# A change to a kernel

A Trainium2 kernel in raw Bass. Each change is traced through the code before it is run; then its result is given, and at the end why.

## The inputs

From the reference program:

~~~python
D_MODEL = 1024
BATCH = 1
SEQ = 256
DEPTH = 2
ATT_HEADS = 8
ATT_HEAD_DIM = 64
ATT_V_DIM = 2 * ATT_HEAD_DIM
ROPE_DIM = ATT_HEAD_DIM // 4
ROPE_THETA = 500000.0
Q_BLOCK = 128
SSM_INNER = 2 * D_MODEL
SSM_HEAD_DIM = 64
SSM_HEADS = SSM_INNER // SSM_HEAD_DIM
SSM_GROUPS = 8
SSM_STATE = 128
SSM_CONV = 5
SSM_CHUNK = 128
DT_MIN = 0.001
DT_MAX = 0.1
PEER_HEADS = 8
PEER_KEYS = 128
PEER_EXPERTS = PEER_KEYS * PEER_KEYS
PEER_KEY_DIM = 256
PEER_HALF = PEER_KEY_DIM // 2
PEER_TOPK = 16
PEER_BLOCK = 128
RMS_EPS = 1e-6
Q_COLS = ATT_HEADS * 2 * ATT_HEAD_DIM
K_COLS = ATT_HEADS * 2 * ATT_HEAD_DIM
V_COLS = ATT_HEADS * ATT_V_DIM
Z_COLS = SSM_INNER
XBC_COLS = SSM_INNER + 2 * SSM_GROUPS * SSM_STATE
DT_COLS = 2 * SSM_HEADS
GATE_COLS = 2 * D_MODEL
IN_COLS = Q_COLS + K_COLS + V_COLS + Z_COLS + XBC_COLS + DT_COLS + GATE_COLS
kernel_name = "hybrid_diffattn_ssd_peer_encoder"
~~~

The reference program's inputs, by name, type and shape:

~~~text
x: float32 [1, 256, 1024]
positions: int32 [1, 256]
norm1_g: float32 [2, 1024]
w_in: float32 [2, 1024, 11328]
gate_b: float32 [2, 2048]
diff_lam: float32 [2, 4, 64]
subln_g: float32 [2, 128]
w_att_br: float32 [2, 1024, 1024]
conv_w: float32 [2, 5, 4096]
conv_b: float32 [2, 4096]
dt_bias: float32 [2, 2, 32]
a_log: float32 [2, 2, 32]
d_skip: float32 [2, 32]
ssm_norm_g: float32 [2, 2048]
w_ssm_br: float32 [2, 2048, 1024]
w_out: float32 [2, 1024, 1024]
norm2_g: float32 [2, 1024]
peer_wq: float32 [2, 1024, 2048]
peer_keys: float32 [2, 8, 2, 128, 128]
peer_u: float32 [2, 16384, 1024]
peer_v: float32 [2, 16384, 1024]
final_g: float32 [1024]
~~~

## The kernel

This version passes the check below. Parts that the changes do not touch are left out, as marked.

~~~python
import math
from contextlib import ExitStack
import numpy as np
import concourse.bass as bass
from concourse import mybir
F32 = mybir.dt.float32
U32 = mybir.dt.uint32
I32 = mybir.dt.int32
ALU = mybir.AluOpType
ACT = mybir.ActivationFunctionType
AX = mybir.AxisListType
DEPTH, SEQ, DM = 2, 256, 1024
P = 128
TB = SEQ // P
KD = DM // P
HEADS, HD, VD = 8, 64, 128
ROPE = HD // 4
THETA = 500000.0
INNER, SH, SP_, GROUPS, STATE, CONV = 2048, 32, 64, 8, 128, 5
HPG = SH // GROUPS
XT = INNER // P
NXBC = (INNER + 2 * GROUPS * STATE) // P
PH, PK, TOPK = 8, 128, 16
EXPERTS = PK * PK
SLOTS = PH * TOPK
EPS = 1e-6
NEG = -3.0e38
C_QK, C_V, C_XBC, C_GATT, C_GSSM, C_SSM, C_OUT, C_WQ, CHUNKS = 0, 4, 6, 14, 22, 24, 28, 30, 34
C_Z, C_ATT = (16, 17, 19, 21), (18, 20)
BESIDE = [[("z", 3), ("a", 0)], [("a", 1)], [("z", 4), ("z", 5)], [("a", 2)], [("a", 3), ("z", 6)], [("z", 7)],
# ... lines 31 to 38 stand in the diff
PARTS = [(0, 0, 1), (0, 1, 1), (0, 2, 2), (0, 4, 2), (0, 6, 2), (1, 0, 2), (1, 2, 2), (1, 4, 2), (1, 6, 2)]
DIAG = (0, 3, 4, 5)
PARAM_SIZES = [("n1g", KD), ("n2g", KD), ("sng", XT), ("cw", NXBC * CONV), ("cb", NXBC), ("gb", 2 * KD),
               ("sub", 1), ("dsk", XT), ("dtb", 2 * SH), ("alog", 2 * SH), ("lam", 4 * HD), ("laminit", 1), ("row0", 1)]
PARAM = {}
FILL = {f: M_NORM2 + i for i, f in enumerate(ROUTE_FILLS)}
QUERY_SLOT = {f[1:]: i % 2 for i, f in enumerate(f for f in ROUTE_FILLS if f[0] == "q")}
def unit_tiles(t0, b):
    return 2 if b == 0 and t0 < 4 else 4
# ... lines 48 to 54 left out
HB = P // 2
CONST_SIZES = [("ident", P), ("tri_le", P), ("tri_ge", P), ("ones", P), ("blocks", HB), ("sign", 1), ("iota", TOPK), ("freq", 1)]
# ... lines 57 to 59 left out
    CONST[_n] = (_at, _at + _s)
    _at += _s
NCONST = _at
PAIR = 2
RING_PAIRS = 5
RING = PAIR * RING_PAIRS
BLOCK_PAIRS = SLOTS // PAIR
LAYER_PAIRS = TB * BLOCK_PAIRS
TAIL = LAYER_PAIRS - 2
LAYER_STEPS = TAIL + PAIR * 2
def tail_index(m, s):
    return PAIR * (m - TAIL) + s
def pair_steps(m):
    return [(m + 1, range(PAIR))] if m < TAIL else [(TAIL + tail_index(m, s) + 1, range(s, s + 1)) for s in range(PAIR)]
LOG_TERMS = [1.0 / (2 * k + 1) for k in range(8, 0, -1)]
class Count:
    def __init__(self, sem, per_layer):
        self.sem, self.per_layer = sem, per_layer
    def at(self, layer, n):
        return layer * self.per_layer + n
class Steps:
    def __init__(self, eng, count, layer):
        self.eng, self.count, self.layer, self.n = eng, count, layer, 0
    def do(self, ins):
        self.n += 1
        ins.then_inc(self.count.sem, 1)
    def wait(self):
        self.eng.wait_ge(self.count.sem, self.count.at(self.layer, self.n))
def bc(ap, axis, n):
    shape = list(ap.shape)
    shape.insert(axis, n)
    return ap.unsqueeze(axis).broadcast_to(shape)
def encoder_kernel(nc, x, positions, consts, params, w_stream, w_dt, keys_t, norm2_rows, final_row,
                   peer_uv, out):
    with ExitStack() as ctx:
# ... lines 95 to 97 left out
        def place(at, name, shape, dt=F32):
# ... lines 99 to 104 left out
        x_tok = fixed("x_tok", [P, TB, DM])
        hT = fixed("hT", [P, KD, SEQ])
# ... lines 107 to 114 left out
        rstd = fixed("rstd", [P, TB])
# ... lines 116 to 133 left out
        ident, tri_le, tri_ge, ones = const("ident"), const("tri_le"), const("tri_ge"), const("ones")
        arena = base[0]
        at = arena
        xbc, at = place(at, "xbc", [P, NXBC, SEQ])
        qk, at = place(at, "qk", [P, 2 * HEADS, SEQ])
        x_tm, _ = place(at - 2 * HEADS * SEQ * 4, "x_tm", [P, TB, INNER])
        attT, _ = place(at, "attT", [P, KD, SEQ])
        low, _ = place(at + KD * SEQ * 4, "low", [P, 2 * P])
        v_tok, at = place(at + KD * SEQ * 4, "v_tok", [P, TB, DM])
        zT, at = place(at, "zT", [P, XT, SEQ])
        partner, _ = place(at - XT * SEQ * 4, "partner", [P, 2 * HEADS, SEQ])
        gateT, at = place(at, "gateT", [P, 2 * KD, SEQ])
        temps = at
        m_mat, at = place(at, "m_mat", [P, 2, 6, HPG, P])
        cbm, at = place(at, "cbm", [P, 2, 4, P])
        fbuf, at = place(at, "fbuf", [P, 3, HPG, TB, P])
        dt_v, at = place(at, "dt_v", [P, TB, 2 * SH])
        a_v, at = place(at, "a_v", [P, TB, 2 * SH])
        f_col, at = place(at, "f_col", [P, TB, 2 * SH])
        off_b, at = place(at, "off_b", [P, 2 * SH])
        sp, at2 = place(temps + 16384, "sp", [P, 6, TB * 2 * SH])
        c_tmp, at2 = place(at2, "c_tmp", [P, 2, 2, SEQ])
        xn, _ = place(temps, "xn", [P, TB, DM])
# ... lines 157 to 161 left out
        r_bc, _ = place(temps + 8192, "r_bc", [P, SEQ])
        trig, _ = place(temps + 9216, "trig", [P, 4, SEQ])
        pos_i, _ = place(temps + 8192, "pos_i", [P, SEQ], I32)
        o_view = fbuf[:, 0:2].rearrange("p n r b l -> p (n r b l)").rearrange("p (b h e) -> p b h e", b=TB, h=HEADS)
        cs_rows, _ = place(temps + 20480, "cs_rows", [P, TB, P])
        at = arena
        pair_a, at = place(at, "ring_a", [P, PAIR, 2 * DM])
        wq3, at = place(at, "wq3", [P, 4096])
        pair_c, _ = place(at, "ring_c", [P, PAIR, 2 * DM])
        wq0, at = place(at, "wq0", [P, 4096])
        pair_d, _ = place(at, "ring_d", [P, PAIR, 2 * DM])
        out1, at = place(at, "out1", [P, 4096])
        wq2, at = place(at, "wq2", [P, 4096])
        pair_f, at = place(at, "ring_f", [P, PAIR, 2 * DM])
        pair_w = w_ring[:, 0, :].rearrange("p (s n) -> p s n", s=PAIR)
        ring = [pair_a, pair_w, pair_d, pair_f, pair_c]
        h2, at = place(at, "h2", [P, TB, DM])
        sc, at = place(at, "sc", [P, 5, 4, PK])
        qryT, at = place(at, "qryT", [P, 2, 4, P])
        keys, at = place(at, "keys", [P, 2 * PH, PK])
        g2row, at = place(at, "g2row", [P, DM])
        eq, _ = place(at, "eq", [P, 2, TOPK, TOPK])
        cand, at = place(at, "cand", [P, 2, TOPK, TOPK])
        vals, at = place(at, "vals", [P, 4, TOPK])
        idxs, at = place(at, "idxs", [P, 4, TOPK], U32)
        best, at = place(at, "best", [P, 2, TOPK])
        posn, at = place(at, "posn", [P, 2, TOPK], U32)
        idxf, at = place(at, "idxf", [P, 4, TOPK])
        ab_u, at = place(at, "ab_u", [P, 2, 2 * TOPK], U32)
        ab_f, at = place(at, "ab_f", [P, 2, 2 * TOPK])
        selv, at = place(at, "selv", [P, 2, 2 * TOPK])
        ex_i, at = place(at, "ex_i", [P, TB, SLOTS], U32)
        gsum, at = place(at, "gsum", [P, TB, PH])
        gate_w, at = place(at, "gate_w", [P, TB, PH, TOPK])
        act_u, at = place(at, "act_u", [P, TB, SLOTS])
        gel, at = place(at, "gel", [P, TB, SLOTS])
        wgt, at = place(at, "wgt", [P, TB, SLOTS])
        diag, at = place(at, "diag", [P, 2 * PAIR, HB])
        bank = [ctx.enter_context(nc.psum_tensor(f"bank{i}", [P, 512], F32)) for i in range(8)]
        def two(b):
            return bank[b][:].rearrange("p (j t) -> p j t", j=2)
        def once(name):
            return ctx.enter_context(nc.semaphore(name))
        def sem(name, per_layer):
            return Count(once(name), per_layer)
# ... lines 207 to 227 left out
        xn_ready = sem("xn_ready", 3)
        bank_full = sem("bank_full", FILLS)
        bank_empty = sem("bank_empty", FILLS)
# ... lines 231 to 256 left out
        mix_empty = sem("mix_empty", 4 + 4 + 4)
# ... lines 258 to 275 left out
        yrms_ready = sem("yrms_ready", 1)
        m_scaled = sem("m_scaled", GROUPS)
        peer_loaded = sem("peer_loaded", 32)
# ... lines 279 to 284 stand in the diff
        tail_row = [sem(f"tail_row{i}", 16) for i in range(2 * PAIR)]
        early_full = sem("early_full", 2)
        early_empty = sem("early_empty", 2)
# ... lines 288 to 293 left out
        pair_used = sem("pair_used", LAYER_STEPS)
        dve_step = sem("dve_step", DVE_STEPS)
# ... lines 296 to 305 left out
        def _(sync):
            for b in range(TB):
                sync.dma_start(x_tok[:, b, :], x[0, b * P:(b + 1) * P, :]).then_inc(x_loaded[b], 16)
            sync.dma_start(cst[:], consts).then_inc(cst_loaded, 16)
            sync.dma_start(par_all[:], params.rearrange("l p n -> p l n")).then_inc(par_loaded, 16)
            for L in range(DEPTH):
                for c in range(RINGED):
# ... lines 313 to 315 left out
                    if L > 0 and c == 0:
                        sync.wait_ge(pair_used.sem, pair_used.at(L - 1, TAIL + PAIR))
                    if n == 1:
                        sync.dma_start(pos_i[:], positions.broadcast_to([P, SEQ])).then_inc(pos_loaded, 16)
# ... lines 320 to 332 left out
            sync.dma_start(out[0, 0:P, :], h2[:, 0, :]).then_inc(stored, 16)
            sync.wait_ge(out_ready, 1)
            sync.dma_start(out[0, P:SEQ, :], h2[:, 1, :]).then_inc(stored, 16)
            sync.wait_ge(stored, 32)
        @block.tensor
        def _(pe):
            def wait(sig, n, L):
                pe.wait_ge(sig.sem, sig.at(L, n))
            pe.wait_ge(cst_loaded, 16)
            for L in range(DEPTH):
# ... lines 343 to 347 left out
                def turn_normed():
                    wait(xn_ready, 1, L)
# ... lines 350 to 369 left out
                def half(c, u, m, emptied=None):
# ... lines 371 to 508 left out
                wait(bank_empty, M_ATT + 4, L)
# ... lines 510 to 544 left out
                wait(bank_empty, M_GSSM + 4, L)
                wait(mix_empty, 4, L)
# ... lines 547 to 549 left out
                def out_product(b, c, ks):
                    w = (w_ring[:, ring_slot(C_OUT), :] if c == 0 else out1[:]).rearrange("p (k n) -> p k n", k=KD)
                    for k in ks:
                        ins = pe.matmul(bank[4 + 2 * b + c][:], gateT[:, k, b * P:(b + 1) * P], w[:, k, :],
                                        start=(k == 0), stop=(k == KD - 1))
                        if k == 0 and b == c:
                            ins.then_inc(chunk_freed.sem, 1)
                    if ks[-1] == KD - 1:
                        ins.then_inc(mix_full.sem, 1)
                def route_bank(f):
# ... lines 560 to 585 stand in the diff
                    to = route_bank(f)
                    wait(bank_empty, FILL["q", t0, b] + 1, L)
                    for j in range(unit_tiles(t0, b)):
                        ins = pe.matmul(to[:, j * PK:(j + 1) * PK], qryT[:, QUERY_SLOT[t0, b], j, :], keys[:, t0 + j, :],
                                        start=True, stop=True)
# ... lines 591 to 617 stand in the diff
                    pe.wait_ge(mix_empty.sem, mix_empty.at(L, 10 + 2 * b))
                    for k in range(BLOCK_PAIRS):
                        m = BLOCK_PAIRS * b + k
                        for n_step, slots in pair_steps(m):
                            pe.wait_ge(diag_ready.sem, diag_ready.at(L, n_step))
                            for s in slots:
                                for n in range(2):
                                    for half_of in range(2):
                                        tokens = slice(half_of * HB, (half_of + 1) * HB)
                                        ins = pe.matmul(bank[b0 + half_of][n * HB:(n + 1) * HB, :],
                                                        diag[tokens, PAIR * (m % 2) + s, :],
                                                        ring[m % RING_PAIRS][tokens, s, DM + n * 512:DM + (n + 1) * 512],
                                                        start=(k == 0 and s == 0), stop=True, skip_group_check=True)
                            ins.then_inc(pair_used.sem, 1)
                        if m == 0:
                            key_scores(0, 1)
                            pe.wait_ge(wq2_loaded.sem, wq2_loaded.at(L, 16))
                            pe.wait_ge(wq3_loaded.sem, wq3_loaded.at(L, 16))
                        for t0, qb, tiles in LATE:
                            if m in tiles:
                                j = tiles.index(m)
                                query_tiles(t0, qb, range(j, j + 1))
                            if m == tiles[3] + 1:
                                key_scores(t0, qb)
                        if m == BLOCK_PAIRS + 16 and L + 1 < DEPTH:
                            wait(early_normed, 1, L)
                            wait(bank_empty, FILLS, L)
# ... lines 645 to 650 left out
        def _(act):
            def wait(sig, n, L):
                act.wait_ge(sig.sem, sig.at(L, n))
            def squares(u, L, b0, b1):
                for b in range(b0, b1):
                    ins = act.activation(xn[:, b, :], x_tok[:, b, :], ACT.Square, accum_out=ssq[:, b:b + 1])
                ins.then_inc(sq_done.sem, 1)
                wait(ms_ready, u + 1, L)
                act.activation(rms[:, b0:b1], rms[:, b0:b1], ACT.Sqrt).then_inc(rms_ready.sem, 1)
            def gained(m0, gain, L):
                param = param_of(L)
                cols = slice(0 if L == 0 else P, SEQ)
                for j in range(4):
                    wait(bank_full, m0 + j + 1, L)
                    for k in (2 * j, 2 * j + 1):
                        ins = act.activation(hT[:, k, cols], two(j)[:, k % 2, cols], ACT.Copy, scale=param(gain, k, 1))
                    ins.then_inc(bank_empty.sem, 1)
            act.wait_ge(root_set, 1)
            act.activation(warm[:], warm[:], ACT.Sqrt)
            for L in range(DEPTH):
                param = param_of(L)
                if L == 0:
                    act.wait_ge(x_loaded[0], 16)
                    act.activation(xn[:, 0, :], x_tok[:, 0, :], ACT.Square, accum_out=ssq[:, 0:1]).then_inc(sq_done.sem, 1)
# ... lines 675 to 682 left out
                act.activation(aneg[:], param("alog"), ACT.Exp).then_inc(alog_exp.sem, 1)
# ... lines 684 to 688 left out
                for i in range(8):
                    wait(bank_full, M_QK + i + 1, L)
                    act.activation(qk[:, 2 * i:2 * i + 2, :], two(i % 2), ACT.Copy).then_inc(bank_empty.sem, 1)
                def values(i):
                    c, b = divmod(i, 2)
                    wait(bank_full, M_V + i + 1, L)
                    act.activation(v_tok[:, b, c * 512:(c + 1) * 512], bank[i % 2][:], ACT.Copy).then_inc(bank_empty.sem, 1)
# ... lines 696 to 698 left out
                act.activation(lam2[:], lam2[:], ACT.Exp).then_inc(lam_exp.sem, 1)
# ... lines 700 to 752 left out
                for j in range(4):
                    wait(bank_full, M_ATT + j + 1, L)
                    act.activation(attT[:, 2 * j:2 * j + 2, :], two(4 + j), ACT.Copy, scale=subg[:, 0:1])\
                        .then_inc(bank_empty.sem, 1)
                def aside(m):
# ... lines 758 to 761 left out
                    wait(bank_full, m + 1, L)
                    act.activation(zT[:, 2 * i:2 * i + 2, :], two(i % 2), ACT.Silu).then_inc(bank_empty.sem, 1)
                def block_exps(g, ts):
                    for t in ts:
                        wait(diff_ready, 4 * g + t + 1, L)
                        act.activation(m_mat[:, g % 2, DIAG[t]], m_mat[:, g % 2, DIAG[t]], ACT.Exp).then_inc(dec_exp.sem, 1)
# ... lines 768 to 815 left out
                act.dma_start(keys[:], keys_t[L].rearrange("p (t k) -> p t k", k=PK))\
                    .then_inc(peer_loaded.sem, 16)
# ... lines 818 to 839 stand in the diff
                                   bank[f % 4][:, 0:n * PK].rearrange("p (t k) -> p t k", k=PK), ACT.Copy)\
                        .then_inc(bank_empty.sem, 1)
                def gate_exp(p):
# ... lines 843 to 849 stand in the diff
                    m = BLOCK_PAIRS * b + j // PAIR
                    gates = gate_w[:, b].rearrange("p h k -> p (h k)")
                    for n_step, slots in pair_steps(m):
# ... lines 853 to 858 left out
                        for s in slots:
                            ins = act.activation(wgt[:, b, j + s:j + s + 1], gel[:, b, j + s:j + s + 1], ACT.Copy,
                                                 scale=gates[:, j + s:j + s + 1])
                        ins.then_inc(wgt_ready.sem, 1)
                        act.wait_ge(wgt_ready.sem, wgt_ready.at(L, n_step))
                        if m >= 2:
                            act.wait_ge(pair_used.sem, pair_used.at(L, m - 1))
                        for s in slots:
                            ins = act.activation(diag[:, PAIR * (m % 2) + s, :], const("blocks"), ACT.Copy,
                                                 scale=wgt[:, b, j + s:j + s + 1])
# ... lines 869 to 883 stand in the diff
                        m = BLOCK_PAIRS * b + h0 * TOPK // PAIR + i
                        weigh(p, i)
                        if m == BLOCK_PAIRS + 6:
                            if L + 1 == DEPTH:
                                act.dma_start(g2row[:], final_row.broadcast_to([P, DM])).then_inc(peer_loaded.sem, 16)
                            act.wait_ge(x_ready.sem, x_ready.at(L, TB))
                            act.activation(xn[:, 0, :], x_tok[:, 0, :], ACT.Square, accum_out=ssq[:, 0:1]).then_inc(sq_done.sem, 1)
# ... lines 891 to 893 left out
                        if m == BLOCK_PAIRS + 20 and L + 1 < DEPTH:
                            next_param = param_of(L + 1)
                            for k in range(KD):
                                if k % 4 == 0:
                                    wait(early_full, k // 4 + 1, L)
                                ins = act.activation(hT[:, k, 0:P], bank[k // 4][:, k % 4 * P:(k % 4 + 1) * P], ACT.Copy,
                                                     scale=next_param("n1g", k, 1))
                                if k % 4 == 3:
                                    ins.then_inc(early_empty.sem, 1)
                        if m == LAYER_PAIRS - 1:
# ... lines 904 to 911 stand in the diff
                            if m == tiles[3] + 1:
                                query_out(t0, qb)
                            if m == tiles[3] + 2:
                                scores_out(t0, qb)
            act.wait_ge(x_ready.sem, x_ready.at(DEPTH, 1))
            squares(0, DEPTH, 1, TB)
        @block.vector
        def _(dve):
            def wait(sig, n, L):
                dve.wait_ge(sig.sem, sig.at(L, n))
# ... lines 922 to 951 left out
            for L in range(DEPTH):
                param = param_of(L)
                st = Steps(dve, dve_step, L)
                def step(ins):
                    st.do(ins)
                    st.wait()
# ... lines 958 to 973 left out
                ins.then_inc(xn_ready.sem, 1)
# ... lines 975 to 1121 left out
                def skip_and_gate(g):
# ... lines 1123 to 1128 left out
                    wait(bank_empty, M_Z + g + 1, L)
# ... lines 1130 to 1158 left out
                wait(bank_empty, M_NORM2, L)
                step(dve.reciprocal(r_bc[:], r_bc[:]))
                step(dve.tensor_tensor(gateT[:, KD:2 * KD, :], gateT[:, KD:2 * KD, :], bc(r_bc[:], 1, KD), ALU.mult))
                for i in range(4):
# ... lines 1163 to 1165 left out
                    dve.tensor_tensor(g, g, s_tmp[:, 0:2, :], ALU.add).then_inc(mix_empty.sem, 1)
                    wait(mix_empty, 4 + i + 1, L)
                def add_half(b, c):
                    n = 8 + 2 * b + c + 1
                    dve.wait_ge(mix_full.sem, mix_full.at(L, n))
                    xs = x_tok[:, b, c * 512:(c + 1) * 512]
                    dve.tensor_tensor(xs, bank[4 + 2 * b + c][:], xs, ALU.add).then_inc(mix_empty.sem, 1)
                def norm(b, meanwhile=lambda: None):
                    root(1 + b, b, b + 1, meanwhile)
                    if b == 0:
# ... lines 1176 to 1183 stand in the diff
                    n, t0 = nh * TOPK, 2 * h0
                    c, j0 = score_slot(t0 // 4 * 4, b), t0 % 4
                    top = range(2 * nh)
                    heads = range(nh)
                    wait(bank_empty, FILL["s", t0, b] + 1, L)
# ... lines 1189 to 1268 left out
                    st.do(dve.scalar_tensor_tensor(out=selv[:, 0, 0:n], in0=selv[:, 0, 0:n], scalar=float(PK),
                                                   in1=selv[:, 1, 0:n], op0=ALU.mult, op1=ALU.add))
                    yield
                    st.wait()
                    dve.tensor_scalar(ex_i[:, b, slots], selv[:, 0, 0:n], param("row0"), None, ALU.add)\
# ... lines 1274 to 1307 stand in the diff
                    for t in range(2):
                        ins = dve.max(vals[:, t, n], sc[:, 0, t, :])
                    step(ins)
                    for t in range(2):
                        dve.max_index(idxs[:, t, n], vals[:, t, n], sc[:, 0, t, :])
                    step(dve.tensor_tensor(cand[:, 0], bc(vals[:, 0, :], 2, TOPK), bc(vals[:, 1, :], 1, TOPK), ALU.add))
# ... lines 1314 to 1334 left out
                    dve.tensor_scalar(ex_i[:, 0, n], selv[:, 0, n], param("row0"), None, ALU.add)\
                        .then_inc(experts_ready.sem, 1)
                def softmax(p):
                    b, h0, nh = PARTS[p]
                    g = gate_w[:, b, h0:h0 + nh, :]
                    dve.wait_ge(best_exp.sem, best_exp.at(L, p + 1))
                    step(dve.tensor_reduce(gsum[:, b, h0:h0 + nh], g, AX.X, ALU.add))
                    step(dve.reciprocal(gsum[:, b, h0:h0 + nh], gsum[:, b, h0:h0 + nh]))
                    dve.tensor_tensor(g, g, bc(gsum[:, b, h0:h0 + nh], 2, TOPK), ALU.mult)\
                        .then_inc(gate_ready.sem, 1)
                def dots(m):
                    b, k = divmod(m, BLOCK_PAIRS)
                    q, turn = m % RING_PAIRS, m // RING_PAIRS + L * len(range(m % RING_PAIRS, TAIL, RING_PAIRS))
                    if m in (0, BLOCK_PAIRS):
                        wait(xn_ready, 2 + b, L)
                    if m < TAIL:
                        dve.wait_ge(gathered[q], 32 * (turn + 1))
                    for s in range(PAIR):
                        if m >= TAIL:
                            wait(tail_row[tail_index(m, s)], 16, L)
                        row = ring[q][:, s, 0:DM]
                        ins = dve.scalar_tensor_tensor(out=row, in0=row, scalar=1.0, in1=h2[:, b, :],
                                                       op0=ALU.mult, op1=ALU.mult,
                                                       accum_out=act_u[:, b, PAIR * k + s:PAIR * k + s + 1])
                        if m >= TAIL or s == PAIR - 1:
                            ins.then_inc(dots_done.sem, 1)
                def take_block(b):
                    dve.wait_ge(pair_used.sem, pair_used.at(L, BLOCK_PAIRS if b == 0 else LAYER_STEPS))
                    for half_of in range(2):
                        tokens = slice(half_of * HB, (half_of + 1) * HB)
                        for n in range(2):
                            xs = x_tok[tokens, b, n * 512:(n + 1) * 512]
# ... lines 1367 to 1384 stand in the diff
                        m = BLOCK_PAIRS * b + h0 * TOPK // PAIR + i
                        dots(m)
                        if m in begun_at:
                            ahead = route(begun_at[m])
                        for _ in range(5 if m < 4 else 4 if m < 13 else 2):
                            next(ahead, None)
                        if i == pairs - (3 if nh == 2 else 2) and p + 1 < len(PARTS):
                            softmax(p + 1)
                        if b == 1 and h0 == 0 and i == 2:
                            take_block(0)
                        if m == BLOCK_PAIRS + 8:
                            wait(sq_done, 4, L)
                            dve.tensor_scalar(rms[:, 0:1], ssq[:, 0:1], 1.0 / DM, EPS, ALU.mult, ALU.add).then_inc(ms_ready.sem, 1)
# ... lines 1398 to 1411 left out
            dve.tensor_scalar(rms[:, 1:2], ssq[:, 1:2], 1.0 / DM, EPS, ALU.mult, ALU.add).then_inc(ms_ready.sem, 1)
            dve.wait_ge(rms_ready.sem, rms_ready.at(DEPTH, 1))
            dve.reciprocal(rstd[:, 1:2], rms[:, 1:2]).then_inc(fin_step, 1)
# ... lines 1415 to 1419 left out
        def _(pool):
            def wait(sig, n, L):
                pool.wait_ge(sig.sem, sig.at(L, n))
            for L in range(DEPTH):
                wait(xn_ready, 1, L)
                pool.memset(partner[:], 0.0).then_inc(partner_clear.sem, 1)
                wait(partner_clear, 1, L)
                for i in range(4):
                    wait(bank_empty, M_QK + 2 * i + 2, L)
# ... lines 1429 to 1436 left out
                wait(bank_full, M_ATT + 4, L)
# ... lines 1438 to 1443 left out
                for n in range(F_UNITS):
# ... lines 1445 to 1452 left out
                    slot, _ = unit(L, g, d)
                    pool.dma_start(fbuf[:, slot].rearrange("p r b l -> p (r b l)"),
                                   rows_dram[L:L + 1, row:row + HPG, :].rearrange("o r t -> o (r t)")
                                   .broadcast_to([P, HPG * TB * P])).then_inc(f_loaded[slot], 16)
                for g in range(2, GROUPS):
# ... lines 1458 to 1464 stand in the diff
                        m = BLOCK_PAIRS * b + h0 * TOPK // PAIR + i
                        q = m % RING_PAIRS
                        if m == TOPK // 2 // PAIR:
                            pool.wait_ge(experts_ready.sem, experts_ready.at(L, 1))
                        if m == 1:
                            pool.wait_ge(mix_full.sem, mix_full.at(L, 11))
                        if m == 2:
                            pool.wait_ge(mix_full.sem, mix_full.at(L, 12))
                        if m == 4:
                            pool.wait_ge(bank_full.sem, bank_full.at(L, FILL["q", 0, 1] + 1))
                        if m >= RING_PAIRS:
# ... lines 1476 to 1485 stand in the diff
def _features(v):
    return v.reshape(DEPTH, -1, P).transpose(0, 2, 1)
def _rows(v):
    return np.broadcast_to(v.reshape(DEPTH, 1, -1), (DEPTH, P, v[0].size))
def _constants():
# ... lines 1491 to 1498 left out
    half = ROPE // 2
# ... lines 1500 to 1509 left out
def kernel(x, positions, norm1_g, w_in, gate_b, diff_lam, subln_g, w_att_br, conv_w, conv_b, dt_bias, a_log, d_skip,
# ... lines 1511 to 1528 left out
    row0 = np.array([[l * EXPERTS] for l in range(DEPTH)], np.float32)
# ... lines 1530 to 1546 left out
    ins, maps = [], {}
# ... lines 1548 to 1555 left out
~~~

## The check

Each version is built for the chip and then run in the instruction-level simulator with its race detector on. The run must end, and the outputs must be finite and agree with the reference within bounds. A version can fail by a data race, a semaphore race, a deadlock, NaN or inf, wrong values, a read of memory that it has not written, or a refusal by the build. The simulator fills memory that was never written with NaN and refuses most reads of bytes that still belong to an earlier tile. The race detector takes semaphore waits and drains, with what follows from them, as order. Queue order serves between TensorE's matmuls and transposes, except in the row-tile case below; on another engine it does not order a compute instruction's write after an earlier compute instruction's read, whatever the distance. It also counts as data races, when nothing orders them, two engines on one PSUM bank and 32-partition quadrant, reads included; two matmuls from different row tiles of one tiling mode into one bank and quadrant; and two Pool instructions in which different Q7 cores both read or both write the same 16 partitions, the cores being counted from each operand's start partition. A wait on an engine's compute instruction covers its earlier compute instructions. Most reads of SBUF or PSUM bytes last written under another tensor's name are refused, padding included.

## Change 1, to the kernel above

~~~diff
--- before.py
+++ after.py
@@ -31,8 +31,8 @@
           [("g", 0), ("g", 1)], [("g", 2)]]
 RINGED = 30
 M_QK, M_V, M_XBC, M_GATT, M_ATT, M_Z, M_GSSM, M_NORM2, FILLS = 4, 12, 16, 32, 36, 40, 48, 52, 74
-ROUTE_FILLS = [("t", 0, 0), ("t", 1, 0), ("q", 0, 0), ("s", 0, 0), ("q", 2, 0), ("s", 2, 0), ("t", 0, 1), ("t", 1, 1),
-               ("q", 0, 1), ("s", 0, 1), ("q", 4, 0), ("s", 4, 0), ("q", 8, 0), ("s", 8, 0), ("q", 12, 0), ("s", 12, 0),
+ROUTE_FILLS = [("t", 0, 0), ("t", 1, 0), ("q", 0, 0), ("s", 0, 0), ("t", 0, 1), ("t", 1, 1), ("q", 0, 1), ("q", 2, 0),
+               ("s", 2, 0), ("s", 0, 1), ("q", 4, 0), ("s", 4, 0), ("q", 8, 0), ("s", 8, 0), ("q", 12, 0), ("s", 12, 0),
                ("q", 4, 1), ("s", 4, 1), ("q", 8, 1), ("s", 8, 1), ("q", 12, 1), ("s", 12, 1)]
 LATE = [(4, 0, (0, 1, 2, 3)), (8, 0, (5, 7, 9, 11)), (12, 0, (15, 17, 19, 21)), (4, 1, (24, 26, 28, 30)),
         (8, 1, (36, 38, 40, 42)), (12, 1, (50, 52, 54, 56))]
@@ -279,6 +279,8 @@
         best_shift = sem("best_shift", len(PARTS))
         best_exp = sem("best_exp", len(PARTS))
         gate_ready = sem("gate_ready", len(PARTS))
+        scores_seen = sem("scores_seen", 1)
+        first_expert = sem("first_expert", 1)
         first_experts = sem("first_experts", 1)
         experts_ready = sem("experts_ready", len(PARTS))
         gathered = [once(f"gathered{q}") for q in range(RING_PAIRS)]
@@ -560,26 +562,27 @@
                     if f >= M_NORM2 + 4:
                         wait(bank_empty, f - 3, L)
                     return bank[f % 4]
-                def turn_block(b):
-                    wait(xn_ready, 2 + b, L)
-                    for j in range(2):
-                        to = route_bank(FILL["t", j, b])
-                        for k in range(4):
-                            ins = pe.transpose(to[:, k * P:(k + 1) * P], h2[:, b, (4 * j + k) * P:(4 * j + k + 1) * P],
-                                               ident)
-                        ins.then_inc(bank_full.sem, 1)
+                def turn_half(b, j):
+                    wait(mix_empty, 9 + 2 * b + j, L)
+                    to = route_bank(FILL["t", j, b])
+                    for k in range(4):
+                        ins = pe.transpose(to[:, k * P:(k + 1) * P], x_tok[:, b, (4 * j + k) * P:(4 * j + k + 1) * P],
+                                           ident)
+                    ins.then_inc(bank_full.sem, 1)
                 def wq(c):
                     return (wq0[:], w_ring[:, ring_slot(C_OUT + 1), :], wq2[:], wq3[:])[c]
-                def query_tiles(t0, b, js):
+                def query_tiles(t0, b, js, ks=range(KD)):
                     f = FILL["q", t0, b]
-                    to = route_bank(f) if js[0] == 0 else bank[f % 4]
+                    to = route_bank(f) if js[0] == 0 and ks[0] == 0 else bank[f % 4]
                     w = wq(t0 // 4).rearrange("p (k n) -> p k n", k=KD)
                     for j in js:
                         col = (t0 % 4 + j) * P
-                        for k in range(KD):
+                        if t0 == 0 and b == 0:
+                            to = bank[(f + j) % 4]
+                        for k in ks:
                             ins = pe.matmul(to[:, j * P:(j + 1) * P], w[:, k, col:col + P],
                                             hT[:, k, b * P:(b + 1) * P], start=(k == 0), stop=(k == KD - 1))
-                    if js[-1] == unit_tiles(t0, b) - 1:
+                    if js[-1] == unit_tiles(t0, b) - 1 and ks[-1] == KD - 1:
                         ins.then_inc(bank_full.sem, 1)
                 def key_scores(t0, b):
                     f = FILL["s", t0, b]
@@ -591,27 +594,35 @@
                         if j == 0 and b == 1 and t0 == 4:
                             ins.then_inc(chunk_freed.sem, 1)
                     ins.then_inc(bank_full.sem, 1)
-                pe.wait_ge(mix_empty.sem, mix_empty.at(L, 8))
                 chunk_wait(C_OUT)
-                out_product(0, 0, range(KD))
+                wait(mix_empty, 7, L)
+                out_product(0, 0, range(6))
+                wait(mix_empty, 8, L)
+                out_product(0, 0, range(6, 8))
                 pe.wait_ge(out1_loaded.sem, out1_loaded.at(L, 16))
-                out_product(0, 1, range(KD))
-                out_product(1, 0, range(5))
-                turn_block(0)
-                out_product(1, 0, range(5, 6))
+                out_product(0, 1, range(4))
+                turn_half(0, 0)
+                out_product(0, 1, range(4, 8))
                 pe.wait_ge(wq0_loaded.sem, wq0_loaded.at(L, 16))
+                wait(bank_empty, FILL["t", 0, 0] + 1, L)
+                query_tiles(0, 0, range(2), range(4))
+                turn_half(0, 1)
+                out_product(1, 0, range(1))
                 wait(bank_empty, FILL["t", 1, 0] + 1, L)
-                query_tiles(0, 0, range(2))
-                out_product(1, 0, range(6, 7))
+                query_tiles(0, 0, range(2), range(4, 8))
+                out_product(1, 0, range(1, 2))
                 pe.wait_ge(peer_loaded.sem, peer_loaded.at(L, 32))
                 key_scores(0, 0)
-                out_product(1, 0, range(7, 8))
-                out_product(1, 1, range(KD))
-                query_tiles(2, 0, range(2))
-                key_scores(2, 0)
-                turn_block(1)
+                out_product(1, 0, range(2, 8))
+                out_product(1, 1, range(5))
+                turn_half(1, 0)
+                out_product(1, 1, range(5, 8))
+                query_tiles(2, 0, range(1))
+                turn_half(1, 1)
                 wait(bank_empty, FILL["t", 1, 1] + 1, L)
                 query_tiles(0, 1, range(4))
+                query_tiles(2, 0, range(1, 2))
+                key_scores(2, 0)
                 chunk_wait(C_OUT + 1)
                 for b in range(TB):
                     b0 = 4 + 2 * b
@@ -818,22 +829,30 @@
                 act.dma_start(g2row[:], norm2_rows[L:L + 1].broadcast_to([P, DM])).then_inc(peer_loaded.sem, 16)
                 wait(yms_ready, 1, L)
                 act.activation(r_bc[:], r_bc[:], ACT.Sqrt).then_inc(yrms_ready.sem, 1)
-                def turned(b):
-                    for j in range(2):
-                        f = FILL["t", j, b]
-                        wait(bank_full, f + 1, L)
-                        act.activation(hT[:, 4 * j:4 * j + 4, b * P:(b + 1) * P],
-                                       bank[f % 4][:].rearrange("p (k t) -> p k t", k=4), ACT.Copy)\
-                            .then_inc(bank_empty.sem, 1)
+                def turned(j):
+                    f = FILL["t", j, 1]
+                    wait(bank_full, f + 1, L)
+                    for k in range(4):
+                        ins = act.activation(hT[:, 4 * j + k, P:SEQ], bank[f % 4][:, k * P:(k + 1) * P], ACT.Copy,
+                                             scale=param("n2g", 4 * j + k, 1))
+                    ins.then_inc(bank_empty.sem, 1)
                 def query_out(t0, b):
                     f, n = FILL["q", t0, b], unit_tiles(t0, b)
                     wait(bank_full, f + 1, L)
+                    if t0 == 0 and b == 0:
+                        for j in range(n):
+                            ins = act.activation(qryT[:, QUERY_SLOT[t0, b], j, :], bank[(f + j) % 4][:, j * P:(j + 1) * P],
+                                                 ACT.Copy)
+                        ins.then_inc(bank_empty.sem, 1)
+                        return
                     act.activation(qryT[:, QUERY_SLOT[t0, b], 0:n, :],
                                    bank[f % 4][:, 0:n * P].rearrange("p (j t) -> p j t", j=n), ACT.Copy)\
                         .then_inc(bank_empty.sem, 1)
                 def scores_out(t0, b):
                     f, n, j = FILL["s", t0, b], unit_tiles(t0, b), t0 % 4
                     wait(bank_full, f + 1, L)
+                    if b == 0 and t0 == 0:
+                        wait(scores_seen, 1, L)
                     if b == 1 and t0 >= 4:
                         act.wait_ge(experts_ready.sem, experts_ready.at(L, t0 // 4 + 2))
                     act.activation(sc[:, score_slot(t0, b), j:j + n, :],
@@ -843,7 +862,7 @@
                     b, h0, nh = PARTS[p]
                     g = gate_w[:, b, h0:h0 + nh, :]
                     act.wait_ge(best_shift.sem, best_shift.at(L, p + 1))
-                    act.activation(g, g, ACT.Exp).then_inc(best_exp.sem, 1)
+                    act.activation(g, g, ACT.Exp, scale=rstd[:, b:b + 1]).then_inc(best_exp.sem, 1)
                 def weigh(p, i):
                     b, h0, nh = PARTS[p]
                     j = TOPK * h0 + PAIR * i
@@ -869,15 +888,16 @@
                         ins.then_inc(diag_ready.sem, 1)
                 act.wait_ge(mix_empty.sem, mix_empty.at(L, 10))
                 squares(1, L, 0, 1)
-                turned(0)
                 query_out(0, 0)
                 scores_out(0, 0)
+                turned(0)
+                gate_exp(0)
                 act.wait_ge(mix_empty.sem, mix_empty.at(L, 12))
                 squares(2, L, 1, 2)
+                turned(1)
+                query_out(0, 1)
                 query_out(2, 0)
-                gate_exp(0)
                 scores_out(2, 0)
-                turned(1)
                 for p, (b, h0, nh) in enumerate(PARTS):
                     pairs = nh * TOPK // PAIR
                     for i in range(pairs):
@@ -904,8 +924,6 @@
                             act.activation(warm[:], const("ones")[:, 0:1], ACT.Sqrt)
                         if i == pairs - (5 if nh == 2 else 3) and p + 1 < len(PARTS):
                             gate_exp(p + 1)
-                        if m == 0:
-                            query_out(0, 1)
                         if m == 1:
                             scores_out(0, 1)
                         for t0, qb, tiles in LATE:
@@ -1176,8 +1194,15 @@
                         wait(peer_loaded, 32, L)
                     dve.scalar_tensor_tensor(out=h2[:, b, :], in0=x_tok[:, b, :], scalar=rstd[:, b:b + 1], in1=g2row[:],
                                              op0=ALU.mult, op1=ALU.mult).then_inc(xn_ready.sem, 1)
+                def turned(j):
+                    f = FILL["t", j, 0]
+                    wait(bank_full, f + 1, L)
+                    dve.tensor_tensor(hT[:, 4 * j:4 * j + 4, 0:P], bank[f % 4][:].rearrange("p (k t) -> p k t", k=4),
+                                      bc(param("n2g", 4 * j, 4), 2, P), ALU.mult).then_inc(bank_empty.sem, 1)
                 add_half(0, 0)
+                turned(0)
                 add_half(0, 1)
+                turned(1)
                 norm(0)
                 def route(p):
                     b, h0, nh = PARTS[p]
@@ -1274,34 +1299,42 @@
                         .then_inc(experts_ready.sem, 1)
                 def first_eight():
                     half = TOPK // 2
-                    n = slice(0, half)
-                    wait(bank_empty, FILL["s", 0, 0] + 1, L)
+                    n, rest = slice(0, half), slice(1, half)
+                    f = FILL["s", 0, 0]
+                    wait(bank_full, f + 1, L)
                     for t in range(2):
-                        ins = dve.max(vals[:, t, n], sc[:, 0, t, :])
+                        ins = dve.max(vals[:, t, n], bank[f % 4][:, t * PK:(t + 1) * PK])
                     step(ins)
                     for t in range(2):
-                        dve.max_index(idxs[:, t, n], vals[:, t, n], sc[:, 0, t, :])
+                        ins = dve.max_index(idxs[:, t, n], vals[:, t, n], bank[f % 4][:, t * PK:(t + 1) * PK])
+                    ins.then_inc(scores_seen.sem, 1)
+                    wait(scores_seen, 1, L)
+                    step(dve.tensor_copy(idxf[:, 0:2, n], idxs[:, 0:2, n]))
+                    step(dve.scalar_tensor_tensor(out=selv[:, 0, 0:1], in0=idxf[:, 0, 0:1], scalar=float(PK),
+                                                  in1=idxf[:, 1, 0:1], op0=ALU.mult, op1=ALU.add))
+                    dve.tensor_scalar(ex_i[:, 0, 0:1], selv[:, 0, 0:1], param("row0"), None, ALU.add)\
+                        .then_inc(first_expert.sem, 1)
                     flat = cand[:, 1].rearrange("p i j -> p (i j)")[:, 0:half * half]
                     step(dve.tensor_tensor(flat.rearrange("p (i j) -> p i j", j=half), bc(vals[:, 0, n], 2, half),
                                            bc(vals[:, 1, n], 1, half), ALU.add))
                     step(dve.max(best[:, 0, n], flat))
                     step(dve.max_index(posn[:, 0, n], best[:, 0, n], flat))
                     dve.tensor_scalar(ab_u[:, 0, n], posn[:, 0, n], 3, None, ALU.logical_shift_right)
-                    dve.tensor_scalar(ab_u[:, 1, n], posn[:, 0, n], 7, None, ALU.bitwise_and)
-                    step(dve.tensor_copy(idxf[:, 0:2, n], idxs[:, 0:2, n]))
+                    step(dve.tensor_scalar(ab_u[:, 1, n], posn[:, 0, n], 7, None, ALU.bitwise_and))
                     step(dve.tensor_copy(ab_f[:, :, n], ab_u[:, :, n]))
                     e = eq[:, :, n, n]
                     step(dve.tensor_tensor(e, bc(ab_f[:, :, n], 3, half), bc(bc(const("iota")[:, n], 1, half), 1, 2),
                                            ALU.is_equal))
                     step(dve.tensor_tensor(e, e, bc(idxf[:, 0:2, n], 2, half), ALU.mult))
                     step(dve.tensor_reduce(selv[:, :, n], e, AX.X, ALU.add))
-                    step(dve.scalar_tensor_tensor(out=selv[:, 0, n], in0=selv[:, 0, n], scalar=float(PK),
-                                                  in1=selv[:, 1, n], op0=ALU.mult, op1=ALU.add))
-                    dve.tensor_scalar(ex_i[:, 0, n], selv[:, 0, n], param("row0"), None, ALU.add)\
+                    step(dve.scalar_tensor_tensor(out=selv[:, 0, rest], in0=selv[:, 0, rest], scalar=float(PK),
+                                                  in1=selv[:, 1, rest], op0=ALU.mult, op1=ALU.add))
+                    dve.tensor_scalar(ex_i[:, 0, rest], selv[:, 0, rest], param("row0"), None, ALU.add)\
                         .then_inc(first_experts.sem, 1)
                 def other_eight():
                     half = TOPK // 2
                     n = slice(half, TOPK)
+                    wait(bank_empty, FILL["s", 0, 0] + 1, L)
                     for t in range(2):
                         ins = dve.match_replace(sc[:, 0, t, :], vals[:, t, 0:half], sc[:, 0, t, :], NEG)
                     step(ins)
@@ -1367,18 +1400,16 @@
                             ins = dve.tensor_tensor(xs, bank[4 + 2 * b + half_of][n * HB:(n + 1) * HB, :], xs, ALU.add)
                     ins.then_inc(x_ready.sem, 1)
                 first_eight()
-                add_half(1, 0)
                 others = other_eight()
                 next(others)
+                add_half(1, 0)
+                next(others)
                 add_half(1, 1)
-                next(others)
                 norm(1, lambda: next(others))
                 next(others, None)
                 softmax(0)
-                ahead = route(1)
-                for _ in range(4):
-                    next(ahead)
-                begun_at = {6: 2, 14: 3, 28: 4, 44: 5, 60: 6, 76: 7, 92: 8}
+                ahead = None
+                begun_at = {0: 1, 6: 2, 14: 3, 28: 4, 44: 5, 60: 6, 76: 7, 92: 8}
                 for p, (b, h0, nh) in enumerate(PARTS):
                     pairs = nh * TOPK // PAIR
                     for i in range(pairs):
@@ -1458,7 +1489,7 @@
                     add_squares(g)
                 for p, (b, h0, nh) in enumerate(PARTS):
                     if p == 0:
-                        wait(first_experts, 1, L)
+                        wait(first_expert, 1, L)
                     else:
                         pool.wait_ge(experts_ready.sem, experts_ready.at(L, p + 1))
                     for i in range(nh * TOPK // PAIR):
@@ -1476,10 +1507,12 @@
                             pool.wait_ge(pair_used.sem, pair_used.at(L, m - RING_PAIRS + 1))
                         for s in range(PAIR):
                             j = TOPK * h0 + PAIR * i + s
+                            if m == 0 and s == 1:
+                                wait(first_experts, 1, L)
                             pool.indirect_dma_start(ring[q][:, s, :], None, peer_uv,
                                                     bass.IndirectOffsetOnAxis(ap=ex_i[:, b, j:j + 1], axis=0))\
                                 .then_inc(gathered[q] if m < TAIL else tail_row[tail_index(m, s)].sem, 16)
-DVE_STEPS = 292
+DVE_STEPS = 294
 def _columns(w, parts):
     d, k, n = w.shape
     return w.reshape(d, k // P, P, parts, n // parts).transpose(0, 3, 2, 1, 4).reshape(d, parts, P, -1)
~~~

### Trace

1. The diff, hunk by hunk.
 - ROUTE_FILLS is reordered, so fill numbers, `f % 4` banks and QUERY_SLOT change.
 - Semaphores `scores_seen` and `first_expert` are added.
 - PE: `turn_half` transposes x_tok instead of h2. `query_tiles` gains `ks`, and unit (0,0) is spread over two banks.
 - PE schedule: the out products, turns and queries are interleaved anew, and the wait on mix_empty 8 is split into 7 and 8.
 - ACT: `turned` serves block 1 with gain n2g. `query_out` and `scores_out` get special cases, the exp is scaled by rstd, and the order around gate_exp(0) changes. `query_out(0, 1)` leaves m == 0.
 - DVE: a new `turned` serves block 0. `first_eight` reads PSUM and issues one expert early. The `others` calls move, and route(1) starts at m = 0.
 - Pool: waits first_expert, then first_experts before s = 1 of m = 0. DVE_STEPS goes from 292 to 294.

2. Fill numbers from 52: t00=52 (bank 0), t10=53 (1), q00=54 (2), s00=55 (3), t01=56 (0), t11=57 (1), q01=58 (2), q20=59 (3), s20=60 (0), s01=61 (1), q40=62 (2). Does PE complete fills in this order? turn_half(0,0), turn_half(0,1), q00 on its second `ks`, s00, turn_half(1,0), turn_half(1,1), q01, q20 on its second tile, s20, and s01 at m = 0. The first part of q20, `range(1)`, has js[-1]=0 and increments nothing. The counts agree.

3. Do the split groups of q00 damage each other? f=54 puts j=0 in bank 2 and j=1 in bank 3, each opened by k=0 with start and finished by ks 4..7. Between them come only bank 1 (turn) and bank 5 and 6 products. The Trainium skill's PSUM page says a starting matmul clears bits over its own bank and quadrants only, so separate banks keep both sums. key_scores(0,0) then writes bank 3 after `wait(bank_empty, FILL["q", t0, b] + 1, L)`, which follows ACT's read of both banks.

4. Bank reuse: t01 (56) waits for 53, t11 for 54, q01 for 55, q20 (59) for 56, which is s00 emptied from bank 3. s20 waits for 57 and s01 for 58. Each names the previous fill of its bank.

5. Out products: k 0..5 follow mix_empty 7 and k 6, 7 follow 8. DVE raises 5..8 over four two-column groups. The slices of those groups are in left-out lines. mix_full still rises 9..12 in the order (0,0), (0,1), (1,0), (1,1).

6. x_tok reads: `wait(mix_empty, 9 + 2 * b + j, L)` is the count raised by add_half(b, j), writer of that half. hT halves are written by DVE and PE waits 53 and 54 before ks 0..3 and 4..7. The gain operand is SBUF beside one PSUM input, which is legal.

7. qryT slots: q00=0, q01=1, q20=0, q40=1. q20's copy overwrites slot 0 after scores_out(0,0) has waited for s00 full, hence after PE's read. q40's copy at m = 4 or later follows scores_out(0,1).

8. `first_eight`: DVE reads bank 3 after bank_full 56. ACT's copy waits `scores_seen`, so the two engines do not meet in the bank. idxs is complete at that wait. ex_i column 0 is written before first_expert and columns 1..7 before first_experts; Pool waits for each before its gather. selv is rewritten after intervening step waits. The steps grow by the one-column product and by the ab_u step: 292 + 2 = 294.

9. route(1) now gets 5·4 + 4·2 = 28 calls before m = 6 replaces `ahead`. Can it be cut short? route(3), begun at 14 and replaced at 28, has 14·2 = 28 calls for two heads and is enough in the passing schedule. route(1) has one head. Its yields are partly left out, but nothing printed makes it longer.

10. ACT now runs gate_exp(0) before squares(2). It needs best_shift 1 from other_eight, whose middle is left out. Two segments are run before norm(1), the third inside it. Whether best_shift lies in the first two cannot be read from the printed lines, so no deadlock can be claimed.

11. Ring storage against weights. `pair_c, _ = place(at, "ring_c", ...)` and `wq0, at = place(at, "wq0", [P, 4096])` start at the same address; 2·2048 equals 4096 floats, so they are the same bytes. ring[4] is pair_c, so the gather of m = 4 overwrites wq0. Who still reads wq0? wq(t0 // 4) gives wq0 for t0 = 0 and t0 = 2: q00, q20 and q01.

12. The guard is `if m == 4: pool.wait_ge(bank_full.sem, bank_full.at(L, FILL["q", 0, 1] + 1))`, value 59. Formerly q20 preceded q01, so this covered all three. Now the order is `query_tiles(0, 1, range(4))`, then `query_tiles(2, 0, range(1, 2))`. The second reads wq0 columns 384..511 of all eight k and raises bank_full to 60. The wait at 59 is met before those eight matmuls finish.

13. Does another wait of Pool at m = 4 close this? m >= RING_PAIRS is false at 4. experts_ready 1 also stands at m = 4; mix_full 11 and 12 precede q01. experts_ready 1 comes from DVE's other_eight, which waits s00 emptied. Around it DVE waits mix_full 12 and, in norm(1), on squares(2). On ACT, squares(2) comes before turned(1), query_out(0,1) and query_out(2,0). None of these follows q20. scores_seen and first_experts depend on s00 only. No printed line leads from fill 60 to the gather.

14. That leaves PE reads of wq0 and a Pool-queue DMA write to the same bytes unordered, in each layer. In time the eight matmuls may well finish first, giving right values, but the detector counts only waits as order.

15. Remaining places: m = 1 needs w_ring slot 0 free after mix_full 11, the end of (1,0). m = 2 needs out1 free after mix_full 12. Both orders are kept. rstd[:, 0] is written in norm(0), before best_shift; rstd[:, 1] precedes the routes of block 1.

16. Weighing: the unordered overwrite of wq0 by the m = 4 gather follows from printed lines on every schedule. A deadlock around gate_exp(0) is only possible and rests on unseen lines. The forecast is a data race between the gather into ring_c and PE's second q20 tile.

Verdict before the run: it fails with a data race (chance of passing: 6 in 100).

### Result

The version failed with a data race.

~~~text
RaceCondition: Single-core race (core 0)
WRITE(ring_c_101) without proper synchronization with prior op READ(wq0_102) which is PE instruction #1303, but this WRITE is only synchronized with PE instructions through #1302. The current op is SDMA packets on SWDGE queue 0 (qPoolDynamic) engines 0,1,2,3,4,5,6,7,8,9,10,11,12,13,14,15 (#41 on engine 0).
Prior Instruction I-1751 :  PE Matmult out=[dt.float32@bank3_set+128:[[512, 128], [1, 128]]] in=[dt.float32@hT_50_set:[[2048, 128], [1, 128]], dt.float32@wq0_102_set+384:[[4096, 128], [1, 128]]] start_tensor_calc=True stop_tensor_calc=False tile_size=(128, 128) tile_position=(0, 0) 
Current Instruction I-13407 :  PL DMACopy out=[dt.float32@ring_c_101_set:[[4096, 128], [1, 2048]]] in=[dt.float32@in_peer_uv_set:[[2048, 32768], [1, 2048]], dt.uint32@ex_i_122_set+8:[[256, 128], [1, 1]], R[Pool_last_index_13405]] queue=qPoolDynamic mode=Copy oob_is_err=True cce_op=AluOpType.bypass single_packet=False ant_dge_precooked=False  update:S[gathered4]+=16
~~~

## Trying a fix

Steps 11 to 14 found this: the gather of m = 4 into `ring_c` is ordered only through PE #1302, the end of q01, while #1303 opens q20's second tile at `wq0` +384 into `bank3` +128. The repair must cover fill 60 before that gather; its own guard can name q20.

~~~diff
--- before.py
+++ after.py
@@ -1503,5 +1503,5 @@
                             pool.wait_ge(mix_full.sem, mix_full.at(L, 12))
                         if m == 4:
-                            pool.wait_ge(bank_full.sem, bank_full.at(L, FILL["q", 0, 1] + 1))
+                            pool.wait_ge(bank_full.sem, bank_full.at(L, FILL["q", 2, 0] + 1))
                         if m >= RING_PAIRS:
                             pool.wait_ge(pair_used.sem, pair_used.at(L, m - RING_PAIRS + 1))
~~~

Fill 60 is raised by the last matmul of q20, the last reader of `wq0`, and PE order puts q00 and q01 before it. q20 waits for no gather, so the later count brings no cycle on printed lines. The gather's column 8 shows that experts_ready 1 had already come, which eases the doubt of step 10. Left are faults further on: route(1) cut short at m = 6, or left-out users of the reordered fills. A pass is more likely than not. Chance of passing: 82 in 100.

The patched version passed the check.

The run confirms that waiting for fill 60 orders the `ring_c` gather after PE's reads of `wq0`, and that no second fault shows; it was not made on a chip. The patch cures the fault. It gives up the overlap of that gather with q20's second tile. Another place is the PE schedule: both q20 tiles before q01, with `ROUTE_FILLS`, the fill waits and ACT's calls `query_out(0, 1)` and `query_out(2, 0)` reordered to match, would let the old guard stand.

## Why change 1 failed

In the passing kernel both tiles of q20 stood before q01, so the q01 wait covered them. The rule comes from the check: a wait on an engine's compute instruction covers that engine's earlier compute instructions, not later ones. On a chip only semaphores join PE and the DMA, so the hazard is real; the eight matmuls may usually finish first, so harm is unclear (not run).

The trace in hindsight. The forecast was right; steps 11 to 13 decided it. Step 3 is false in "only bank 1 (turn) and bank 5 and 6 products": `out_product(0, 1, range(4, 8))` precedes the first q00 part, so only banks 1 and 6 come between. Step 14 is false in "the detector counts only waits as order": drains count too, and queue order between most TensorE instructions. Steps 5, 9 and 10 rested partly on left-out lines. The patched version ran to its end with right values, so step 10's possible deadlock did not occur, and route(1) in step 9 was likely not cut short.

To carry over. When work is reordered around a buffer that a DMA later overwrites under another name, list every reader of those bytes and check that what the DMA waits for covers each of them in the new order.
